# A change to a kernel

A Trainium2 kernel in raw Bass. Each change is traced through the code before it is run; then its result is given, and at the end why.

## The inputs

From the reference program:

~~~python
D_MODEL = 1024
BATCH = 1
SEQ = 256
DEPTH = 2
GRID_W = 64
CTX_LEN = 256
N_MIXERS = 2
N_ATTN_LAYERS = (DEPTH + 1) // 2
N_LRU_LAYERS = DEPTH // 2
HEAD_DIM = 64
N_HEADS = 16
N_KV_HEADS = 4
GROUP = N_HEADS // N_KV_HEADS
WINDOW = 128
ATTN_BLOCK = 128
ROPE_THETA = 10000.0
D_RNN = 1280
LRU_BLOCKS = 16
LRU_BLOCK_W = D_RNN // LRU_BLOCKS
CONV_W = 4
CONV_LEFT = 2
LRU_C = 8.0
N_EXPERTS = 64
TOP_K = 8
N_GROUPS = 8
TOPK_GROUPS = 4
D_EXPERT = 256
ROUTED_SCALE = 2.5
MOE_BLOCK = 128
RMS_EPS = 1e-6
kernel_name = 'hybrid_swa_sink_rglru_moe_dit'
~~~

The reference program's inputs, by name, type and shape:

~~~text
x: float32 [1, 256, 1024]
c: float32 [1, 1024]
ctx: float32 [1, 256, 1024]
c_ctx: float32 [1024]
ada_w: float32 [2, 1024, 6144]
ada_b: float32 [2, 6144]
norm1_g: float32 [2, 1024]
norm2_g: float32 [2, 1024]
attn_w_qkv: float32 [1, 1024, 1536]
attn_w_o: float32 [1, 1024, 1024]
attn_sink: float32 [1, 16]
lru_w_in: float32 [1, 1024, 2560]
lru_conv_w: float32 [1, 4, 1280]
lru_conv_b: float32 [1, 1280]
lru_wa: float32 [1, 2, 16, 80, 80]
lru_ba: float32 [1, 2, 1280]
lru_wx: float32 [1, 2, 16, 80, 80]
lru_bx: float32 [1, 2, 1280]
lru_lam: float32 [1, 2, 1280]
lru_w_out: float32 [1, 1280, 1024]
moe_router_w: float32 [2, 1024, 64]
moe_router_bias: float32 [2, 64]
moe_w_gate: float32 [2, 64, 1024, 256]
moe_w_up: float32 [2, 64, 1024, 256]
moe_w_down: float32 [2, 64, 256, 1024]
shared_w_gate: float32 [2, 1024, 256]
shared_w_up: float32 [2, 1024, 256]
shared_w_down: float32 [2, 256, 1024]
final_g: float32 [1024]
~~~

## The kernel

This version passes the check below. Parts that the changes do not touch are left out, as marked.

~~~python
import math
import concourse.bass as bass
from concourse import mybir
from contextlib import ExitStack
F32 = mybir.dt.float32
BF16 = mybir.dt.bfloat16
F32R = mybir.dt.float32r
I32 = mybir.dt.int32
U32 = mybir.dt.uint32
ALU = mybir.AluOpType
ACT = mybir.ActivationFunctionType
AX = mybir.AxisListType
P = 128
D = 1024
KD = D // P
SEQ = 256
CTX = 256
TOK = SEQ + CTX
LAT_TILES = SEQ // P
TILES = TOK // P
NMOD = 6
SH1, SC1, GATE1, SH2, SC2, GATE2 = range(NMOD)
EPS = 1e-6
GRID_W = 64
ROPE_THETA = 10000.0
HEADS = 16
KV = 4
GROUP = HEADS // KV
HD = 64
QD = HEADS * HD
# ... lines 31 to 33 left out
SCALE = HD ** -0.5
NEG = -1e30
RNN = 1280
# ... lines 37 to 42 left out
TOPK = 8
GROUPS = 8
PER_GROUP = EXPERTS // GROUPS
# ... lines 46 to 59 left out
FIELD = {}
# ... lines 61 to 65 left out
class Chain:
    def __init__(self, eng, sem):
        self.eng, self.sem, self.n = eng, sem, 0
# ... lines 69 to 74 left out
class Core:
    def __init__(self, nc, stack, ins, table, out):
        self.nc, self.stack, self.ins, self.out = nc, stack, ins, out
        self.table_dram = table
        self.mod_rows = nc.dram_tensor("mod_rows", (2, 2, NMOD * D), F32, kind="Internal").ap()
        self.h2_rows = nc.dram_tensor("h2_rows", (TOK, D), F32, kind="Internal").ap()
        self.y_rows = nc.dram_tensor("y_rows", (TOK * TOPK, D), F32, kind="Internal").ap()
        self.mod_layer = 0
        self.sems = []
    def sem(self, name):
        self.sems.append(self.nc.alloc_semaphore(name=name))
        return self.sems[-1]
# ... lines 87 to 92 left out
    def mod_slots(self, first, n):
        return self.mods[:, first:first + n, :] if first < 8 else self.mods_rest[:, first - 8:first - 8 + n, :]
    def mod(self, t, m):
        return self.mod_slots(MOD_SLOT[self.mod_layer][t // LAT_TILES][m], 1)[:, 0, :]
    def mod_source(self, layer, stream, a, b):
        rows = self.mod_rows[layer, stream, a * D:b * D]
        return rows.partition_broadcast(P).rearrange("p (m d) -> p m d", d=D)
# ... lines 100 to 186 stand in the diff
                dve.wait_ge(x_in, 48)
# ... lines 188 to 211 stand in the diff
        self.squared, self.rooted = g.sem(tag + "_squared"), g.sem(tag + "_rooted")
        self.steps, self.ready = g.sem(tag + "_steps"), g.sem(tag + "_ready")
    def act(self, act, t):
# ... lines 215 to 217 left out
        act.activation(g.root[:, t:t + 1], g.sumsq[:, t:t + 1], ACT.Sqrt, bias=g.eps[:, 0:1], scale=1.0 / D).then_inc(self.rooted, 1)
    def dve(self, dve, t):
        g, h = self.g, self.g.h[:, t, :]
        dve.wait_ge(self.rooted, t + 1)
        dve.reciprocal(g.rstd[:, t:t + 1], g.root[:, t:t + 1]).then_inc(self.steps, 1)
        dve.wait_ge(self.steps, 2 * t + 1 if self.shift else t + 1)
        rows = dve.scalar_tensor_tensor(h, g.x[:, t, :], g.rstd[:, t:t + 1], self.gain(t), ALU.mult, ALU.mult)
        if self.shift is None:
            rows.then_inc(self.ready, 1)
            return
        rows.then_inc(self.steps, 1)
        dve.wait_ge(self.steps, 2 * t + 2)
        dve.tensor_tensor(h, h, self.shift(t), ALU.add).then_inc(self.ready, 1)
def qkv_phase(g, qT, kT, v):
    nc, ins = g.nc, g.ins
    PAIRS = HEADS // 2
    CH = 256
    NCH = QKV // CH
    HALF_Q = QD // 2
    with ExitStack() as st:
        sb = lambda n, s, d=F32: st.enter_context(nc.sbuf_tensor(n, s, d))
        h_hi = sb("n1_h_hi", [P, KD, TOK], F32R)
        h_lo = sb("n1_h_lo", [P, KD, TOK], F32R)
        w_hi = sb("qkv_w_hi", [P, 2, KD, CH], F32R)
        w_lo = sb("qkv_w_lo", [P, 2, KD, CH], F32R)
# ... lines 243 to 248 stand in the diff
        w_first = [g.sem(f"qkv_w_first{m}") for m in range(WPARTS)]
        hturned, h_high, h_split, hi_s, lo_s = (g.sem("qkv_" + n) for n in ("hturned", "h_high", "h_split", "hi_s", "lo_s"))
# ... lines 251 to 254 left out
        BANKS = 3
        on_dve = lambda n: jobs[n][1] < LAT_TILES and jobs[n][0] < NCH - 1
# ... lines 257 to 262 stand in the diff
        with nc.Block() as block:
            @block.sync
            def _(sp):
                src = ins["attn_w_qkv"][0].rearrange("(p k) n -> p k n", k=KD)
                for n, (c, k0, k1) in enumerate(parts):
# ... lines 268 to 270 left out
                    if c < NCH - 2:
                        half, a = divmod(c, 2)
                        for s in range(2):
                            c0 = half * HALF_Q + s * (HALF_Q // 2) + a * (CH // 2)
                            sp.dma_start(w[:, c % 2, k0:k1, s * (CH // 2):(s + 1) * (CH // 2)],
                                         src[:, k0:k1, c0:c0 + CH // 2]).then_inc(done, 16)
                    else:
                        sp.dma_start(w[:, c % 2, k0:k1, :], src[:, k0:k1, c * CH:(c + 1) * CH]).then_inc(done, 16)
            def chunk_loaded(c):
                return 16 * sum((2 if b < NCH - 2 else 1) for b in range(1, c + 1) if b % 2 == c % 2)
            def turned_out(copy, m, done):
                kind, i = chunks[m]
                ps = g.ps[:, 6 + m % 2, :]
                if kind == "q":
                    copy(qT[:, i, :], ps).then_inc(done, 1)
                else:
                    copy(kT[0:HD, i, 0, :], ps[0:HD, :]).then_inc(done, 1)
# ... lines 288 to 323 left out
            def _(dve):
                chain = Chain(dve, chain_s)
                def rows_low(t):
                    for b in range(2):
                        dve.wait_ge(h_high, 2 * t + b + 1)
                        part = (slice(None), slice(4 * b, 4 * b + 4), slice(t * P, (t + 1) * P))
# ... lines 330 to 345 left out
                halves = lambda a: a.rearrange("p (h x s f) -> p h x s f", x=2, s=2, f=HD // 4)
                for n, (c, t) in enumerate(jobs):
# ... lines 348 to 352 left out
                    c0, s0 = (FIELD[f][0] + t * HD for f in ("rope_c", "rope_s"))
# ... lines 354 to 356 left out
                    chain.done(dve.tensor_tensor(heads(out), heads(ps), cos, ALU.mult))
                    for s in range(2):
                        last = chain.done(dve.tensor_tensor(halves(rot)[:, :, :, s, :], halves(ps)[:, :, :, 1 - s, :],
                                                            sin[:, None, :, s, :].to_broadcast([P, nh, 2, HD // 4]), ALU.mult))
# ... lines 361 to 366 stand in the diff
                    turned_out(dve.tensor_copy, m, turned_v)
# ... lines 368 to 373 stand in the diff
                    if t:
                        pe.wait_ge(h_split, 2 * t)
                    for k in range(KD):
                        last = pe.transpose(g.ps[:, k // 4, (k % 4) * P:(k % 4 + 1) * P], g.h[:, t, k::KD], g.ident)
                    last.then_inc(hturned, 1)
                turn_rows(0)
                for n, (c, t) in enumerate(jobs):
# ... lines 381 to 385 left out
                    for k in range(KD):
# ... lines 387 to 390 left out
                        tok = slice(t * P, (t + 1) * P)
                        for m, (h, wp) in enumerate(((h_hi, w_hi), (h_lo, w_hi), (h_hi, w_lo))):
                            cols = wp[:, c % 2, k, :]
                            if c < NCH - 2:
                                cols = cols.rearrange("p (s g d) -> p g s d", s=2, d=HD)
# ... lines 396 to 401 stand in the diff
                    if m >= 2:
                        pe.wait_ge(turned_a if m % 2 else turned_v, m // 2)
                    for t in range(TILES):
                        src = qk[:, t, (QD if kind == "k" else 0) + i * P:(QD if kind == "k" else 0) + (i + 1) * P]
                        last = pe.transpose(g.ps[:, 6 + m % 2, t * P:(t + 1) * P], src, g.ident)
                    last.then_inc(turned, 1)
def attention_phase(g, qT, kT, v, o):
    nc, ins = g.nc, g.ins
# ... lines 410 to 414 left out
    with ExitStack() as st:
        sb = lambda n, s, d=F32: st.enter_context(nc.sbuf_tensor(n, s, d))
# ... lines 417 to 427 left out
        HALF = HEADS // 2
        with nc.Block() as block:
            @block.sync
            def _(sp):
                sp.dma_start(sink[:], ins["attn_sink"][0].partition_broadcast(P)).then_inc(sink_in, 16)
# ... lines 433 to 479 left out
                def finish(n):
                    t, hs = n // 2, slice(n % 2 * HALF, (n % 2 + 1) * HALF)
                    dve.wait_ge(biased, HALF * (n + 1))
                    dve.tensor_tensor(sinkexp[:, t, hs], nbias[:, t, hs], sink[:, hs], ALU.add).then_inc(sink_arg, 1)
                    dve.wait_ge(sink_exp, n + 1)
                    dve.wait_ge(exped, HALF * (n + 1))
                    chain.link(dve.tensor_tensor(rowsum[:, t, hs], rowsum[:, t, hs], sinkexp[:, t, hs], ALU.add))
                    chain.link(dve.reciprocal(rowsum[:, t, hs], rowsum[:, t, hs]))
                    dve.wait_ge(mixed, HALF * (n + 1))
                    dve.tensor_tensor(o[:, t, n % 2 * 512:(n % 2 + 1) * 512].rearrange("p (h d) -> p h d", d=HD),
                                      g.ps[:, O_BANK + n % 2, :].rearrange("p (h d) -> p h d", d=HD),
                                      rowsum[:, t, hs, None].to_broadcast([P, HALF, HD]), ALU.mult).then_inc(o_evac, 1)
# ... lines 492 to 511 left out
            def _(act):
# ... lines 513 to 522 left out
                for u in range(len(units) + AHEAD):
                    if u < len(units):
# ... lines 525 to 530 left out
                        act.activation(prob[:, u % S_BANKS, k0:TOK], g.ps[:, u % S_BANKS, k0:TOK], ACT.Exp,
                                       bias=nbias[:, t, hd:hd + 1], scale=SCALE, accum_out=rowsum[:, t, hd:hd + 1]).then_inc(exped, 1)
                    if u >= LAG and (u - LAG) % 2 == 1 and u - LAG < len(units):
                        copy(u - LAG)
# ... lines 535 to 541 stand in the diff
        sb = lambda n, s, d=F32: st.enter_context(nc.sbuf_tensor(n, s, d))
# ... lines 543 to 549 stand in the diff
        w_ready = [g.sem(f"{tag}_w_ready{i}") for i in range(nk // WG)]
        turned, done, h_stored = g.sem(tag + "_turned"), g.sem(tag + "_done"), g.sem(tag + "_h_stored")
        hturned, hT_done = g.sem(tag + "_hturned"), g.sem(tag + "_hT_done")
        g.h_stored, g.h_stores = h_stored, tiles
        norm = NormRows(g, tag + "_n2", lambda t: g.mod(t, SH2), lambda t: g.mod(t, SC2))
# ... lines 555 to 568 stand in the diff
                    if rows > kp:
                        sp.wait_ge(padded[i % 2], i // 2 + 1)
                    sp.dma_start(w[0:kp, WG * i:WG * (i + 1), :], w_dram[:, WG * i:WG * (i + 1), :]).then_inc(w_ready[i], 16)
                for t in range(tiles):
                    sp.wait_ge(norm.ready, t + 1)
                    sp.dma_start(g.h2_rows[t * P:(t + 1) * P, :], g.h[:, t, :]).then_inc(h_stored, 16)
            @block.tensor
            def _(pe):
                def turn_rows(t):
                    pe.wait_ge(norm.ready, t + 1)
# ... lines 579 to 582 left out
                    last.then_inc(hturned, 1)
# ... lines 584 to 591 left out
                for t in range(tiles):
# ... lines 593 to 597 left out
                    for k in range(nk):
                        if t == 0 and k % WG == 0:
                            pe.wait_ge(w_ready[k // WG], 16)
                        for j in range(2):
# ... lines 602 to 607 stand in the diff
                turn_rows(tiles - 1)
            @block.scalar
            def _(act):
                for dst, stream, r0, r1 in late_mods:
                    act.dma_start(g.mod_slots(dst, r1 - r0), g.mod_source(g.mod_layer, stream, r0, r1)).then_inc(mod_in, 16)
                if src is not None:
# ... lines 614 to 617 left out
                def rows_turned(t):
                    act.wait_ge(hturned, t + 1)
# ... lines 620 to 622 left out
                for t in range(tiles):
                    act.wait_ge(added, t + 1)
# ... lines 625 to 630 left out
            def _(dve):
                if src is not None:
                    for t in range(tiles):
                        dve.wait_ge(turned, t + 1)
                        dve.tensor_copy(srcT[:, KD // 2:KD, t * P:(t + 1) * P],
                                        g.ps[:, 1, :].rearrange("p (k c) -> p k c", c=P)).then_inc(turned_v, 1)
                if rows > kp:
# ... lines 638 to 643 stand in the diff
                    dve.wait_ge(done, t + 1)
                    if t >= 2:
                        dve.wait_ge(added, t - 1)
                    y = g.ps[:, 4 + 2 * (t % 2):6 + 2 * (t % 2), :].rearrange("p a b -> p (a b)")
                    dve.tensor_tensor(gated[:, t % 2, :], y, g.mod(t, GATE1), ALU.mult).then_inc(gated_s, 1)
# ... lines 649 to 654 stand in the diff
        self.slot = sb(n + "slot", [P, tiles, EXPERTS])
        self.entry = sb(n + "entry", [P, tiles, EXPERTS, 3])
        self.expert = sb(n + "expert", [1, NBMAX], I32)
        self.count = sb(n + "count", [1, 1], I32)
class ExpertWeights:
    def __init__(self, g, sb, layer):
        ins, tag = g.ins, f"m{layer}_"
        self.wgu = sb(tag + "wgu", [P, 2, 2, KD, FE])
        self.wd = sb(tag + "wd", [P, 2, KF, D])
        self.wgu_in = [g.sem(f"{tag}wgu_in{q}") for q in range(2)]
        self.wd_in = [g.sem(f"{tag}wd_in{q}") for q in range(2)]
        self.gate_up_w = [ins[n][layer].rearrange("e (p k) f -> e p k f", k=KD) for n in ("moe_w_gate", "moe_w_up")]
        self.down_w = ins["moe_w_down"][layer].rearrange("e (p j) d -> e p j d", j=KF)
# ... lines 668 to 676 left out
class PairWeights:
    def __init__(self, g, sb, layer):
        ins, tag = g.ins, f"m{layer}_"
        self.wgu = sb(tag + "wgu", [P, 2, 2, KD, FE])
        self.wd = sb(tag + "wd", [P, 2, KF, D])
        self.gate_in, self.up_in, self.down_in = (g.sem(f"{tag}{n}_in") for n in ("gate", "up", "down"))
        self.gate_w, self.up_w = (ins[n][layer].rearrange("e (p k) f -> e p k f", k=KD) for n in ("moe_w_gate", "moe_w_up"))
        self.down_w = ins["moe_w_down"][layer].rearrange("e (p j) d -> e p j d", j=KF)
# ... lines 685 to 697 left out
def route_phase(g, layer, tiles, routes, weights):
    nc, ins = g.nc, g.ins
    tag = f"r{layer}"
    E, S = EXPERTS, slots_of(tiles)
    full = tiles * P // S
    with ExitStack() as st:
        sb = lambda n, s, d=F32: st.enter_context(nc.sbuf_tensor(f"{tag}_{n}", s, d))
        sem = lambda n: g.sem(f"{tag}_{n}")
# ... lines 706 to 713 left out
        gated = g.h[:, 2, :]
# ... lines 715 to 734 left out
        w_in, wgu_in, wd_in = sem("w_in"), sem("wgu_in"), sem("wd_in")
# ... lines 736 to 744 left out
            def _(sp):
                sp.dma_start(wr[:], ins["moe_router_w"][layer].rearrange("(p k) e -> p k e", k=KD)).then_inc(w_in, 16)
                sp.dma_start(rbias[:], ins["moe_router_bias"][layer].partition_broadcast(P)).then_inc(w_in, 16)
                sp.dma_start(wgu[:, 0, :, :], ins["shared_w_gate"][layer].rearrange("(p k) f -> p k f", k=KD)).then_inc(wgu_in, 16)
                sp.dma_start(wgu[:, 1, :, :], ins["shared_w_up"][layer].rearrange("(p k) f -> p k f", k=KD)).then_inc(wgu_in, 16)
                sp.dma_start(wd[:], ins["shared_w_down"][layer].rearrange("(p j) d -> p j d", j=KF)).then_inc(wd_in, 16)
                sp.wait_ge(g.h_stored, 16 * g.h_stores)
                weights.prefetch(sp)
# ... lines 753 to 807 left out
            def _(act):
                act.wait_ge(routed, 1)
                act.activation(score[:], g.ps[:, ROUTER, 0:tiles * E].rearrange("p (t e) -> p t e", e=E), ACT.Sigmoid).then_inc(scored, 1)
                for t in range(tiles):
                    act.wait_ge(gu_done, t + 1)
                    act.activation(act_g[:, t, :], g.ps[:, GU + t, 0:FE], ACT.Silu).then_inc(silued, 1)
                for t in range(tiles):
                    act.wait_ge(turned, t + 1)
                    if t >= 2:
                        act.wait_ge(y_done, t - 1)
                    act.activation(hidT[:, t % 2, :, :], g.ps[:, ROUTER, 0:FE].rearrange("p (j c) -> p j c", c=P), ACT.Copy).then_inc(hidT_s, 1)
# ... lines 819 to 906 left out
def expert_phase(g, layer, tiles, routes, weights):
    nc, ins = g.nc, g.ins
    tag = f"m{layer}"
    S = slots_of(tiles)
    last_token, last_row = tiles * P - 1, tiles * P * TOPK - 1
    with ExitStack() as st:
        sb = lambda n, s, d=F32: st.enter_context(nc.sbuf_tensor(f"{tag}_{n}", s, d))
        sem = lambda n: g.sem(f"{tag}_{n}")
# ... lines 915 to 1205 left out
def expert_pair_phase(g, layer, tiles, routes, weights):
    nc = g.nc
    tag = f"m{layer}"
    S = slots_of(tiles)
    last_token, last_row = tiles * P - 1, tiles * P * TOPK - 1
    half = (slice(0, S), slice(S, 2 * S))
    with ExitStack() as st:
        sb = lambda n, s, d=F32: st.enter_context(nc.sbuf_tensor(f"{tag}_{n}", s, d))
        sem = lambda n: g.sem(f"{tag}_{n}")
# ... lines 1215 to 1307 left out
                def project(i, a, loaded, done):
                    pe.wait_ge(loaded, 32 * i + 32)
                    pe.sem_inc(issue, 1)
                    for k in range(KD):
                        for s in range(2):
                            last = pe.matmul(g.ps[half[s], GU, a * FE:(a + 1) * FE], xT[:, k, half[s]], wgu[:, s, a, k, :],
                                             start=(k == 0), stop=(k == KD - 1))
                    last.then_inc(done, 1)
# ... lines 1316 to 1417 left out
def combine_phase(g, layer, tiles):
    nc = g.nc
    tag = f"c{layer}"
    H = D // 2
    jobs = [(t, h) for t in range(tiles) for h in range(2)]
    with ExitStack() as st:
        sb = lambda n, s, d=F32: st.enter_context(nc.sbuf_tensor(f"{tag}_{n}", s, d))
        rows = sb("rows", [P, 4, TOPK, H])
        total = sb("total", [P, 2, H])
        rows_in = [g.sem(f"{tag}_rows_in{q}") for q in range(4)]
        summed, pe_summed, scaled = g.sem(f"{tag}_summed"), g.sem(f"{tag}_pe_summed"), g.sem(f"{tag}_scaled")
        src = g.y_rows[0:tiles * P * TOPK, :].rearrange("(t p k) d -> t p k d", p=P, k=TOPK)
        added, mod_in, stored = g.sem(f"{tag}_added"), g.sem(f"{tag}_mod_in"), g.sem(f"{tag}_stored")
# ... lines 1431 to 1457 left out
            def _(pe):
                for t in range(tiles):
                    pe.wait_ge(rows_in[2 * (t % 2)], 16 * (t // 2 + 1))
                    if t >= 2:
                        pe.wait_ge(scaled, 2 * (t - 1))
                    for k in range(TOPK):
                        last = pe.matmul(g.ps[:, t % 2, :], g.ident, rows[:, 2 * (t % 2), k, :], start=(k == 0), stop=(k == TOPK - 1))
                    last.then_inc(pe_summed, 1)
            @block.scalar
            def _(act):
                for t in range(tiles):
                    act.wait_ge(added, 2 * (t + 1))
                    norm.act(act, t)
# ... lines 1471 to 1492 left out
BA, BX, LAM, CW, CB = 0, 2, 4, 6, 10
def lru_in_phase(g, par, uc, gate, hsum):
    nc, ins = g.nc, g.ins
    CH = 320
    CB_BLOCKS = CH // RW
# ... lines 1498 to 1500 left out
    with ExitStack() as st:
        sb = lambda n, s, d=F32: st.enter_context(nc.sbuf_tensor(n, s, d))
# ... lines 1503 to 1506 left out
        spare = g.mods[:].rearrange("p m d -> p (m d)")
# ... lines 1508 to 1512 left out
        w_ready = [g.sem(f"li_w_ready{q}") for q in range(2)]
        w_first = [g.sem(f"li_w_first{m}") for m in range(WPARTS)]
        hturned, h_high, h_split, hi_s, lo_s = (g.sem("li_" + n) for n in ("hturned", "h_high", "h_split", "hi_s", "lo_s"))
        par_in, par_turned, par_s = g.sem("li_par_in"), g.sem("li_par_turned"), g.sem("li_par_s")
        done, evac, turned, padded = g.sem("li_done"), g.sem("li_evac"), g.sem("li_turned"), g.sem("li_padded")
        padz, chain_s, conv, tap0 = g.sem("li_padz"), g.sem("li_chain"), g.sem("li_conv"), g.sem("li_tap0")
        order = list(range(RNN // CH, 2 * RNN // CH)) + list(range(RNN // CH))
        U = RNN // CH
# ... lines 1521 to 1531 left out
        with nc.Block() as block:
            @block.sync
            def _(sp):
                src = ins["lru_w_in"][0].rearrange("(p k) n -> p k n", k=KD)
                for n, (i, k0, k1) in enumerate(parts):
                    if i >= 2:
                        sp.wait_ge(lo_s, part_of(i - 2) + 1 if i > 2 else WPARTS)
                    sp.dma_start(w[:, i % 2, k0:k1, :], src[:, k0:k1, order[i] * CH:(order[i] + 1) * CH]).then_inc(
                        w_first[n] if i == 0 else w_ready[i % 2], 16)
            @block.gpsimd
            def _(pool):
                for i, name in enumerate(("lru_ba", "lru_bx", "lru_lam")):
                    pool.dma_start(praw[32 * i:32 * i + 32, 0, :], ins[name][0].rearrange("d (n c) -> (d n) c", c=RW)).then_inc(par_in, 16)
                pool.dma_start(praw[0:64, 1, :], ins["lru_conv_w"][0].rearrange("j (n c) -> (j n) c", c=RW)).then_inc(par_in, 16)
                pool.dma_start(praw[64:80, 1, :], ins["lru_conv_b"][0].rearrange("(n c) -> n c", c=RW)).then_inc(par_in, 16)
                pool.memset(upad, 0.0).then_inc(padz, 1)
                pool.wait_ge(padz, 1)
                pool.memset(uc[64:RP, :, :], 0.0).then_inc(padz, 1)
# ... lines 1550 to 1589 left out
            def _(act):
# ... lines 1591 to 1608 left out
                for n, (i, t) in enumerate(jobs):
# ... lines 1610 to 1618 left out
                    for m in blocks_after[n]:
# ... lines 1620 to 1625 left out
                        act.activation(uc[0:RW, m, :].rearrange("p (s c) -> p s c", s=2), upad[:, q, :, 0:SEQ], ACT.Identity,
                                       bias=col(CB, m), scale=col(CW, m)).then_inc(tap0, 1)
            @block.vector
            def _(dve):
                chain = Chain(dve, chain_s)
                def rows_low(t):
                    for b in range(2):
                        dve.wait_ge(h_high, 2 * t + b + 1)
                        part = (slice(None), slice(4 * b, 4 * b + 4), slice(t * P, (t + 1) * P))
# ... lines 1635 to 1664 left out
def lru_scan_phase(g, par, uc, gate, hsum):
    nc, ins = g.nc, g.ins
    IG = 4
    blocks = [(d, ch) for d in range(2) for ch in range(RB)]
# ... lines 1669 to 1675 stand in the diff
        wa = sb("wa", [RP, 2 * RB, RW])
# ... lines 1677 to 1679 left out
        r = g.mods[0:RW, :, :].rearrange("p m d -> p (m d)").rearrange("p (n c) -> p n c", c=TOK)[:, 0:SLOTS, :]
# ... lines 1681 to 1685 left out
        back = g.h[0:RW, 3, 2 * CTX:D].rearrange("p (b c) -> p b c", c=SEQ)
        w_in, wa_padded = [sem("w_in0"), sem("w_in1")], sem("wa_padded")
        w_done, zs, ln_s, chain_s = sem("w_done"), sem("zs"), sem("ln_s"), sem("chain")
# ... lines 1689 to 1694 stand in the diff
                for d in range(2):
                    for dst, name, zeroed in ((wa, "lru_wa", wa_padded), (wx, "lru_wx", padded)):
# ... lines 1697 to 1702 stand in the diff
                    if ch == 0:
                        pe.wait_ge(w_in[d], 32)
                    if j >= GB:
                        pe.wait_ge(sig, 2 * (j - GB + 1))
# ... lines 1707 to 1713 stand in the diff
                            c0 = (n % 2) * SEQ + t * P
                            last = pe.transpose(g.ps[0:RW, m, c0:c0 + P], gate[:, t, n * RW:(n + 1) * RW], g.ident)
                    last.then_inc(gturned, 1)
            @block.scalar
            def _(act):
# ... lines 1719 to 1723 left out
                def sigmoids(gi):
                    for j in groups[gi]:
# ... lines 1726 to 1730 left out
                        act.activation(r[:, j % SLOTS, :], g.ps[0:RW, 2 * (j % GB), :], ACT.Sigmoid, bias=col(BA)).then_inc(sig, 1)
                        if j >= IG:
                            act.wait_ge(bus, j - IG + 1)
                        act.activation(ig[:, j % IG, :], g.ps[0:RW, 2 * (j % GB) + 1, :], ACT.Sigmoid, bias=col(BX)).then_inc(sig, 1)
# ... lines 1735 to 1754 left out
            def _(pool):
                for n, t in enumerate((wx, hsum)):
                    pool.memset(t[64:RP, :, :], 0.0).then_inc(padded, 1)
                    pool.wait_ge(padded, n + 1)
                for j in range(len(blocks)):
                    n = j % SLOTS
                    pool.wait_ge(exps, 2 * j + 1)
                    if j >= 2:
                        pool.wait_ge(omts, j - 1)
                    pool.tensor_tensor(sq[:, j % 2, :], a[:, n, :], a[:, n, :], ALU.mult).then_inc(sqs, 1)
            @block.vector
            def _(dve):
# ... lines 1767 to 1785 left out
                def inputs(gi):
                    for j in groups[gi]:
                        dve.wait_ge(sig, 2 * j + 2)
                        dve.tensor_tensor(bu[:, j % SLOTS, :], ig[:, j % IG, :], uc[0:RW, blocks[j][1], :], ALU.mult).then_inc(bus, 1)
                def complements(gi):
                    for j in groups[gi]:
                        dve.wait_ge(exps, 2 * j + 2)
                        dve.wait_ge(sqs, j + 1)
                        dve.scalar_tensor_tensor(r[:, j % SLOTS, :], sq[:, j % 2, :], 1.0, r[:, j % SLOTS, :], ALU.add, ALU.mult).then_inc(omts, 1)
                def recur(gi):
                    for j in groups[gi]:
# ... lines 1797 to 1801 left out
                        lat, ctx = slice(0, SEQ), slice(SEQ, TOK)
                        if d == 0:
                            chain.link(dve.tensor_tensor_scan(hc[:, j % 2, :], A[:, ctx], B[:, ctx], 0.0, ALU.mult, ALU.add))
                            dve.tensor_tensor_scan(hsum[0:RW, ch, :], A[:, lat], B[:, lat], hc[:, j % 2, CTX - 1:CTX], ALU.mult, ALU.add).then_inc(scans, 1)
                        else:
                            rev = lambda v: v[:, ::-1]
                            chain.link(dve.tensor_tensor_scan(rev(hc[:, j % 2, :]), rev(A[:, ctx]), rev(B[:, ctx]), 0.0, ALU.mult, ALU.add))
                            chain.link(dve.tensor_tensor_scan(rev(back[:, j % 2, :]), rev(A[:, lat]), rev(B[:, lat]), hc[:, j % 2, 0:1], ALU.mult, ALU.add))
                            dve.tensor_tensor(hsum[0:RW, ch, :], hsum[0:RW, ch, :], back[:, j % 2, :], ALU.add).then_inc(scans, 1)
                inputs(0)
                for gi in range(len(groups)):
                    complements(gi)
# ... lines 1814 to 1819 stand in the diff
                    both = hsum[0:RW, 2 * m:2 * m + 2, :]
                    dve.tensor_tensor(both, both, g.ps[0:RW, m, :].rearrange("p (n c) -> p n c", n=2), ALU.mult).then_inc(gated, 1)
def backbone(nc, ins, table, out):
    with ExitStack() as stack:
        g = Core(nc, stack, ins, table, out)
        sb = lambda n, s, d=F32: stack.enter_context(nc.sbuf_tensor(n, s, d))
        g.table = sb("table", [P, TABLE_W])
        g.x = sb("x_stream", [P, TILES, D])
        g.ident_bf, g.before_bf, g.ones_bf = (sb(n, [P, P], BF16) for n in ("ident_bf", "before_bf", "ones_bf"))
        g.mask_bf = sb("mask_bf", [P, LAT_TILES * SEQ], BF16)
# ... lines 1830 to 1835 stand in the diff
        g.sumsq, g.root, g.rstd = (sb(n, [P, TILES]) for n in ("sumsq", "root", "rstd"))
        g.mods = sb("mods", [P, 8, D])
        with ExitStack() as layer:
            g.mods_rest = layer.enter_context(nc.sbuf_tensor("mods_rest", [P, 4, D], F32))
            ada_phase(g)
            turned = ExitStack()
            with ExitStack() as att:
                sb = lambda n, s, d=F32: att.enter_context(nc.sbuf_tensor(n, s, d))
                qT = sb("qT", [P, HEADS // 2, TOK])
                kT = sb("kT", [P, KV // 2, 2, TOK])
                v = sb("v", [P, TILES, KVD])
                qkv_phase(g, qT, kT, v)
# ... lines 1848 to 1854 stand in the diff
                route_phase(g, 0, TILES, routes, weights)
# ... lines 1856 to 1859 left out
        with ExitStack() as layer:
# ... lines 1861 to 1905 left out
    for layer, tiles in enumerate((TILES, LAT_TILES)):
# ... lines 1907 to 1913 left out
    row = (tok // GRID_W).astype(f)[:, None] * inv
# ... lines 1915 to 1921 left out
def kernel(**inputs):
# ... lines 1923 to 1927 left out
    arrays, ins = {}, {}
    for name in _INS:
        a = _np.ascontiguousarray(inputs[name])
        arrays[f"in_{name}"] = a
        ins[name] = nc.dram_tensor(f"in_{name}", a.shape, _mybir.dt.from_np(a.dtype), kind="ExternalInput").ap()
    arrays["in_table"] = shape_table()
    table = nc.dram_tensor("in_table", arrays["in_table"].shape, F32, kind="ExternalInput").ap()
# ... lines 1935 to 1938 left out
~~~

## The check

Each version is built for the chip and then run in the instruction-level simulator with its race detector on. The run must end, and the outputs must be finite and agree with the reference within bounds. A version can fail by a data race, a semaphore race, a deadlock, NaN or inf, wrong values, a read of memory that it has not written, or a refusal by the build. The simulator fills memory that was never written with NaN and refuses most reads of bytes that still belong to an earlier tile.

## Change 1, to the kernel above

~~~diff
--- before.py
+++ after.py
@@ -100,87 +100,113 @@
     def field(self, name, rows=P):
         a, b = FIELD[name]
         return self.table[0:rows, a:b]
+class AdaGroups:
+    W = 2 * D
+    TILES = 4
+    def __init__(self, g, tag, groups, bank, w, row, gains):
+        self.g, self.groups, self.bank, self.bufs = g, groups, bank, len(w)
+        self.count = len(groups) * KD
+        self.w, self.row, self.gains = w, row, gains
+        bufs = self.bufs
+        self.w_in = [g.sem(f"{tag}_w_in{i}") for i in range(bufs)]
+        self.small, self.used, self.added = g.sem(tag + "_small"), g.sem(tag + "_used"), g.sem(tag + "_added")
+        self.ready, self.stored = g.sem(tag + "_ready"), g.sem(tag + "_stored")
+    def scaled(self, n):
+        part = self.groups[n][1]
+        return {0: (slice(64, 128), "norm1_g", 2), 2: (slice(0, 64), "norm2_g", 0)}.get(part)
+    def smalls(self):
+        return sum(4 + (2 if self.scaled(n) else 0) for n in range(len(self.groups)))
+    def load_small(self, q):
+        ins = self.g.ins
+        for n, (layer, part) in enumerate(self.groups):
+            for j in range(self.TILES):
+                c0 = part * self.W + j * 512
+                q.dma_start(self.row[32 * j:32 * j + 32, n, :], ins["ada_b"][layer, c0:c0 + 512].partition_broadcast(32)).then_inc(self.small, 16)
+            if self.scaled(n):
+                _, name, first = self.scaled(n)
+                for j in range(2):
+                    rows = slice(32 * (first + j), 32 * (first + j) + 32)
+                    q.dma_start(self.gains[rows, :], ins[name][layer, j * 512:j * 512 + 512].partition_broadcast(32)).then_inc(self.small, 16)
+    def load(self, q, m):
+        n, k = divmod(m, KD)
+        layer, part = self.groups[n]
+        if m >= self.bufs:
+            q.wait_ge(self.used, m - self.bufs + 1)
+        src = self.g.ins["ada_w"][layer].rearrange("(p k) n -> p k n", k=KD)[:, k, part * self.W:(part + 1) * self.W]
+        q.dma_start(self.w[m % self.bufs], src).then_inc(self.w_in[m % self.bufs], 16)
+    def project(self, pe, m):
+        n, k = divmod(m, KD)
+        if k == 0 and n:
+            pe.wait_ge(self.added, n)
+        pe.wait_ge(self.w_in[m % self.bufs], 16 * (m // self.bufs + 1))
+        for j in range(self.TILES):
+            last = pe.matmul(self.g.ps[32 * j:32 * j + 32, self.bank, :], self.g.cs[:, k, :], self.w[m % self.bufs][:, j * 512:(j + 1) * 512],
+                             start=(k == 0), stop=(k == KD - 1))
+        last.then_inc(self.used, 1)
+    def finish(self, dve, n):
+        dve.wait_ge(self.small, 16 * self.smalls())
+        dve.wait_ge(self.used, KD * (n + 1))
+        dve.tensor_tensor(self.row[:, n, :], self.g.ps[:, self.bank, :], self.row[:, n, :], ALU.add).then_inc(self.added, 1)
+        dve.wait_ge(self.added, n + 1)
+        if self.scaled(n):
+            r = self.scaled(n)[0]
+            dve.scalar_tensor_tensor(self.row[r, n, :], self.row[r, n, :], 1.0, self.gains[r, :], ALU.add, ALU.mult).then_inc(self.ready, 1)
+        else:
+            dve.sem_inc(self.ready, 1)
+    def store(self, q, n):
+        layer, part = self.groups[n]
+        q.wait_ge(self.ready, n + 1)
+        for s in range(2):
+            for j in range(self.TILES):
+                c0 = part * self.W + j * 512
+                q.dma_start(self.g.mod_rows[layer, s:s + 1, c0:c0 + 512], self.row[32 * j + s:32 * j + s + 1, n, :]).then_inc(self.stored, 16)
+    def wait_stored(self, q, n):
+        q.wait_ge(self.stored, 16 * 2 * self.TILES * (n + 1))
 def ada_phase(g):
     nc, ins = g.nc, g.ins
-    HALF = NMOD * D // 2
-    BUFS = 4
-    NB = HALF // 512
     with ExitStack() as st:
         sb = lambda n, s, d=F32: st.enter_context(nc.sbuf_tensor(n, s, d))
-        wbuf = sb("ada_wbuf", [P, BUFS, HALF])
         craw = sb("ada_craw", [P, 2, KD])
-        cs = sb("ada_cs", [P, KD, 2])
-        row = sb("ada_row", [2, 2, HALF])
-        bias = sb("ada_bias", [2, 2, HALF])
-        gains = sb("ada_gains", [2, 2, D])
-        w_ready = [g.sem(f"ada_w_ready{i}") for i in range(BUFS)]
-        small = [g.sem(f"ada_small{i}") for i in range(2)]
-        c_ready, c_silu, used, bank_done = g.sem("ada_c_ready"), g.sem("ada_c_silu"), g.sem("ada_used"), g.sem("ada_bank_done")
-        evac, row_ready, mod_in = g.sem("ada_evac"), g.sem("ada_row_ready"), g.sem("mod_in0")
-        stored, x_in, consts = g.sem("ada_stored"), g.sem("x_in"), g.sem("consts")
-        tiles = [(l, h, k) for l in range(2) for h in range(2) for k in range(KD)]
-        halves = [(l, h) for l in range(2) for h in range(2)]
-        part = lambda h: slice(h * HALF, (h + 1) * HALF)
+        wbuf, arow, again = sb("ada0_w", [P, KD, 2 * D]), sb("ada0_row", [P, 1, 512]), sb("ada0_gains", [P, 512])
+        ada = AdaGroups(g, "ada0", [(0, 0)], 0, [wbuf[:, m, :] for m in range(KD)], arow, again)
+        c_ready, c_silu, cs_clear = g.sem("ada_c_ready"), g.sem("ada_c_silu"), g.sem("ada_cs_clear")
+        mod_in, x_in, consts = g.sem("mod_in0"), g.sem("x_in"), g.sem("consts")
         norm = NormRows(g, "n1", lambda t: g.mod(t, SH1), lambda t: g.mod(t, SC1))
         with nc.Block() as block:
             @block.sync
             def _(sp):
                 sp.dma_start(craw[:, 0, :], ins["c"].rearrange("o (p k) -> p (o k)", k=KD)).then_inc(c_ready, 16)
                 sp.dma_start(craw[:, 1, :], ins["c_ctx"].rearrange("(p k) -> p k", k=KD)).then_inc(c_ready, 16)
-                for n, (l, h, k) in enumerate(tiles):
-                    if n >= BUFS:
-                        half, chunk = divmod(n - BUFS, KD)
-                        if chunk == KD - 1:
-                            sp.wait_ge(bank_done, NB * (half + 1))
-                        else:
-                            sp.wait_ge(used, (KD - 1) * half + chunk + 1)
-                    src = ins["ada_w"][l].rearrange("(p k) n -> p k n", k=KD)[:, k, part(h)]
-                    sp.dma_start(wbuf[:, n % BUFS, :], src).then_inc(w_ready[n % BUFS], 16)
+                for m in range(ada.count):
+                    ada.load(sp, m)
+                ada.store(sp, 0)
+                ada.wait_stored(sp, 0)
+                for stream in range(2):
+                    sp.dma_start(g.mod_slots(2 * stream, 2), g.mod_source(0, stream, SH1, SC1 + 1)).then_inc(mod_in, 16)
             @block.gpsimd
             def _(pool):
+                ada.load_small(pool)
+                pool.dma_start(g.x[:, 0:LAT_TILES, :], ins["x"][0].rearrange("(t p) d -> p t d", p=P)).then_inc(x_in, 16)
+                pool.dma_start(g.x[:, LAT_TILES:TILES, :], ins["ctx"][0].rearrange("(t p) d -> p t d", p=P)).then_inc(x_in, 16)
                 pool.dma_start(g.table[:], g.table_dram).then_inc(x_in, 16)
-                for n, (l, h) in enumerate(halves):
-                    if n == 2:
-                        pool.dma_start(g.x[:, 0:LAT_TILES, :], ins["x"][0].rearrange("(t p) d -> p t d", p=P)).then_inc(x_in, 16)
-                        pool.dma_start(g.x[:, LAT_TILES:TILES, :], ins["ctx"][0].rearrange("(t p) d -> p t d", p=P)).then_inc(x_in, 16)
-                    if n >= 2:
-                        pool.wait_ge(row_ready, n - 1)
-                    pool.dma_start(bias[:, n % 2, :], ins["ada_b"][l, part(h)].partition_broadcast(2)).then_inc(small[n % 2], 16)
-                    pool.dma_start(gains[:, n % 2, :], ins["norm2_g" if h else "norm1_g"][l].partition_broadcast(2)).then_inc(small[n % 2], 16)
             @block.scalar
             def _(act):
                 act.wait_ge(c_ready, 32)
+                act.wait_ge(cs_clear, 1)
                 for s in range(2):
-                    act.activation(cs[:, :, s], craw[:, s, :], ACT.Silu).then_inc(c_silu, 1)
+                    act.activation(g.cs[:, :, s], craw[:, s, :], ACT.Silu).then_inc(c_silu, 1)
                 act.wait_ge(consts, 1)
                 act.wait_ge(x_in, 48)
                 for t in range(TILES):
                     norm.act(act, t)
-                for n, (l, h) in enumerate(halves):
-                    act.wait_ge(row_ready, n + 1)
-                    act.dma_start(g.mod_rows[l, :, part(h)], row[:, n % 2, :]).then_inc(stored, 16)
-                    if l == 0:
-                        act.wait_ge(stored, 16 * (n + 1))
-                        for dst, stream, a, b in MOD_LOADS[h]:
-                            act.dma_start(g.mod_slots(dst, b - a), g.mod_source(0, stream, a, b)).then_inc(mod_in, 16)
-                act.wait_ge(stored, 16 * len(halves))
-                act.wait_ge(mod_in, 16 * (len(MOD_LOADS[0]) + len(MOD_LOADS[1])))
             @block.tensor
             def _(pe):
                 pe.wait_ge(c_silu, 2)
-                for n, (l, h, k) in enumerate(tiles):
-                    pe.wait_ge(w_ready[n % BUFS], 16 * (n // BUFS + 1))
-                    for j in range(NB):
-                        if k == 0 and n:
-                            pe.wait_ge(evac, NB * (n // KD - 1) + j + 1)
-                        last = pe.matmul(g.ps[0:2, j, :], cs[:, k, :], wbuf[:, n % BUFS, j * 512:(j + 1) * 512],
-                                         start=(k == 0), stop=(k == KD - 1))
-                        if k == KD - 1:
-                            last.then_inc(bank_done, 1)
-                    if k < KD - 1:
-                        last.then_inc(used, 1)
+                for m in range(ada.count):
+                    ada.project(pe, m)
             @block.vector
             def _(dve):
+                dve.memset(g.cs[:], 0.0).then_inc(cs_clear, 1)
                 dve.memset(g.eps[:], EPS).then_inc(consts, 1)
                 dve.memset(g.ones_bf[:], 1.0)
                 dve.memset(g.ones[:], 1.0)
@@ -188,24 +214,12 @@
                 dve.tensor_copy(g.ident_bf[:], g.ident)
                 dve.tensor_copy(g.mask_bf[:], g.field("mask"))
                 dve.tensor_copy(g.before_bf[:], g.field("before"))
-                for n in range(len(halves)):
-                    dve.wait_ge(small[n % 2], 32 * (n // 2 + 1))
-                    if n >= 2:
-                        dve.wait_ge(stored, 16 * (n - 1))
-                    for j in range(NB):
-                        cols = slice(j * 512, (j + 1) * 512)
-                        dve.wait_ge(bank_done, NB * n + j + 1)
-                        dve.tensor_tensor(row[:, n % 2, cols], g.ps[0:2, j, :], bias[:, n % 2, cols], ALU.add).then_inc(evac, 1)
-                    dve.wait_ge(evac, NB * (n + 1))
-                    r = row[:, n % 2, D:2 * D]
-                    dve.scalar_tensor_tensor(r, r, 1.0, gains[:, n % 2, :], ALU.add, ALU.mult).then_inc(row_ready, 1)
-                    if n == 1:
-                        dve.wait_ge(mod_in, 16 * (len(MOD_LOADS[0]) + len(MOD_LOADS[1])))
-                        for t in range(TILES):
-                            norm.dve(dve, t)
-MOD_LOADS = [[(0, 0, 0, 3), (5, 1, 0, 3)], [(3, 0, 3, 5), (8, 0, 5, 6), (9, 1, 3, 6)]]
+                ada.finish(dve, 0)
+                dve.wait_ge(mod_in, 32)
+                for t in range(TILES):
+                    norm.dve(dve, t)
 MOD_LOADS1 = [(0, 0, 0, 2), (6, 1, 0, 2), (2, 0, 2, 6)]
-MOD_SLOT = [([0, 1, 2, 3, 4, 8], [5, 6, 7, 9, 10, 11]), ([0, 1, 2, 3, 4, 5], [6, 7])]
+MOD_SLOT = [([0, 1, 4, 5, 8, 9], [2, 3, 6, 7, 10, 11]), ([0, 1, 2, 3, 4, 5], [6, 7])]
 class NormRows:
     def __init__(self, g, tag, shift, gain):
         self.g, self.shift, self.gain = g, shift, gain
@@ -243,6 +257,10 @@
         w = qT[:].rearrange("p m c -> p (m c)").rearrange("p (q k c) -> p q k c", q=2, c=CH)
         qk = sb("qk", [P, TILES, QD + KVD])
         rot = g.h[:, 0, 0:CH]
+        wide = lambda a: a.rearrange("p m d -> p (m d)")
+        ada = AdaGroups(g, "ada1", [(0, 1), (0, 2)], 5, [wide(g.mods[:, 0:2, :]), wide(g.mods[:, 2:4, :]), wide(g.h[:, 2:4, :])],
+                        g.h[:, 1, :].rearrange("p (n c) -> p n c", c=512), g.h[:, 0, 512:1024])
+        g.mod_in = g.sem("mod_in1")
         w_ready = [g.sem(f"qkv_w_ready{q}") for q in range(2)]
         WPARTS = 4
         KW = KD // WPARTS
@@ -257,6 +275,7 @@
         count = lambda n, dve: sum(on_dve(m) == dve for m in range(n + 1))
         parts = [(0, m * KW, (m + 1) * KW) for m in range(WPARTS)] + [(c, 0, KD) for c in range(1, NCH)]
         part_of = lambda c: WPARTS + c - 1
+        ada_after = {4 + m: m for m in range(ada.count)}
         chunks = [("q", m) for m in range(PAIRS)] + [("k", m) for m in range(KV // 2)]
         def evacuated(eng, n):
             eng.wait_ge(evac_v if on_dve(n) else evac_a, count(n, on_dve(n)))
@@ -361,6 +380,9 @@
                     dve.wait_ge(chain_s, last)
                     dve.tensor_tensor(out, out, rot, ALU.add).then_inc(evac_v, 1)
                     dve.wait_ge(evac_v, count(n, True))
+                    if n == 4 + KD + 4:
+                        ada.finish(dve, 0)
+                ada.finish(dve, 1)
                 dve.wait_ge(kz, 1)
                 for m in range(0, len(chunks), 2):
                     dve.wait_ge(turned, m + 1)
@@ -368,6 +390,15 @@
             @block.gpsimd
             def _(pool):
                 pool.memset(kT[:], 0.0).then_inc(kz, 1)
+                pool.wait_ge(hturned, TILES)
+                ada.load_small(pool)
+                for m in range(ada.count):
+                    ada.load(pool, m)
+                for n in range(2):
+                    ada.store(pool, n)
+                    ada.wait_stored(pool, n)
+                    for stream in range(2):
+                        pool.dma_start(g.mod_slots(4 + 4 * n + 2 * stream, 2), g.mod_source(0, stream, 2 + 2 * n, 4 + 2 * n)).then_inc(g.mod_in, 16)
             @block.tensor
             def _(pe):
                 def turn_rows(t):
@@ -396,6 +427,8 @@
                             last = pe.matmul(g.ps[:, 2 + n % BANKS, 0:CH], h[:, k, tok], cols,
                                              start=(k == 0 and m == 0), stop=(k == KD - 1 and m == 2))
                     last.then_inc(projected, 1)
+                    if n in ada_after:
+                        ada.project(pe, ada_after[n])
                 pe.wait_ge(evac_a, count(len(jobs) - 1, False))
                 pe.wait_ge(evac_v, count(len(jobs) - 1, True))
                 for m, (kind, i) in enumerate(chunks):
@@ -535,7 +568,7 @@
                     if u % HALF == 4 and u >= HALF and u < len(units):
                         sink_terms(u // HALF - 1)
                 sink_terms(len(units) // HALF - 1)
-def project_phase(g, tag, w_dram, kp, nk, tiles, srcT=None, src=None):
+def project_phase(g, tag, w_dram, kp, nk, tiles, srcT=None, src=None, spare=None):
     rows = kp if srcT is None else srcT.shape[0]
     nc = g.nc
     with ExitStack() as st:
@@ -543,7 +576,7 @@
         w = sb(tag + "_w", [rows, nk, D])
         if srcT is None:
             srcT = sb(tag + "_srcT", [P, KD, tiles * P])
-        gated = sb(tag + "_gated", [P, 2, D])
+        gated = src[:, 0:2, :] if src is not None else sb(tag + "_gated", [P, 2, D])
         WG = 2
         late_mods = MOD_LOADS1[2:] if g.mod_layer else []
         mod_in = g.sem(tag + "_mod_in")
@@ -555,14 +588,26 @@
         turned_a, turned_v = g.sem(tag + "_turned_act"), g.sem(tag + "_turned_dve")
         gated_s, added = g.sem(tag + "_gated_s"), g.sem(tag + "_added")
         padded = [g.sem(f"{tag}_padded{i}") for i in range(2)]
+        ada = None
+        if spare:
+            qs, ks, vs = spare
+            bufs = [qs[:, 4 * m:4 * m + 4, :].rearrange("p m c -> p (m c)") for m in range(2)] + [ks[:].rearrange("p a b c -> p (a b c)")]
+            ada = AdaGroups(g, "ada2", [(1, 0)], 2, bufs, vs[:, 0:2, :].rearrange("p a b -> p (a b)")[:, None, :],
+                            vs[:, 2:4, :].rearrange("p a b -> p (a b)"))
         with nc.Block() as block:
             def pad(eng, first):
                 for i in range(first, nk // WG, 2):
                     eng.memset(w[64:rows, WG * i:WG * (i + 1), :], 0.0).then_inc(padded[first], 1)
-            if rows > kp:
-                @block.gpsimd
-                def _(pool):
+            @block.gpsimd
+            def _(pool):
+                if rows > kp:
                     pad(pool, 1)
+                if ada:
+                    ada.load_small(pool)
+                    for m in range(ada.count):
+                        ada.load(pool, m)
+                    ada.store(pool, 0)
+                    ada.wait_stored(pool, 0)
             @block.sync
             def _(sp):
                 for i in range(nk // WG):
@@ -602,6 +647,9 @@
                             last = pe.matmul(g.ps[:, 4 + 2 * (t % 2) + j, :], srcT[:, k, t * P:(t + 1) * P],
                                              w[:, k, j * 512:(j + 1) * 512], start=(k == 0), stop=(k == nk - 1))
                     last.then_inc(done, 1)
+                    if ada:
+                        for m in range(2 * t, 2 * t + 2):
+                            ada.project(pe, m)
                     if t >= 2:
                         turn_rows(t - 2)
                 turn_rows(tiles - 2)
@@ -638,6 +686,8 @@
                     pad(dve, 0)
                 if late_mods:
                     dve.wait_ge(mod_in, 16 * len(late_mods))
+                else:
+                    dve.wait_ge(g.mod_in, 64)
                 for t in range(tiles):
                     if t:
                         norm.dve(dve, t - 1)
@@ -649,6 +699,8 @@
                     dve.wait_ge(gated_s, t + 1)
                     dve.tensor_tensor(g.x[:, t, :], g.x[:, t, :], gated[:, t % 2, :], ALU.add).then_inc(added, 1)
                 norm.dve(dve, tiles - 1)
+                if ada:
+                    ada.finish(dve, 0)
 class Routes:
     def __init__(self, sb, layer, tiles):
         n = f"l{layer}_"
@@ -1669,7 +1721,7 @@
     sizes = (4,) * 7 + (2, 2)
     groups = [range(sum(sizes[:i]), sum(sizes[:i + 1])) for i in range(len(sizes))]
     SLOTS = 2 * max(sizes)
-    GB = 4
+    GB = 3
     with ExitStack() as st:
         sb = lambda n, s, d=F32: st.enter_context(nc.sbuf_tensor("ls_" + n, s, d))
         sem = lambda n: g.sem("ls_" + n)
@@ -1689,6 +1741,9 @@
         rates, sig, bus, exps, sqs, omts, roots, scans = (sem(n) for n in ("rates", "sig", "bus", "exps", "sqs", "omts", "roots", "scans"))
         gturned, gated, acts, padded = sem("gturned"), sem("gated"), sem("acts"), sem("padded")
         lam = par[:, LAM * RB:(LAM + 2) * RB]
+        arow, again = sb("ada_row", [P, 2, 512]), sb("ada_gains", [P, 512])
+        bufs = [part.rearrange("p m d -> p (m d)") for part in (g.mods[:, 4:6, :], g.mods[:, 6:8, :], g.x[:, LAT_TILES:TILES, :])]
+        ada = AdaGroups(g, "ada3", [(1, 1), (1, 2)], 7, bufs, arow, again)
         with nc.Block() as block:
             @block.sync
             def _(sp):
@@ -1697,6 +1752,12 @@
                         if d == 0:
                             sp.wait_ge(zeroed, 1)
                         sp.dma_start(dst[0:RW, d * RB:(d + 1) * RB, :], ins[name][0, d].rearrange("n c f -> c n f")).then_inc(w_in[d], 16)
+                ada.load_small(sp)
+                for m in range(ada.count):
+                    ada.load(sp, m)
+                for n in range(2):
+                    ada.store(sp, n)
+                ada.wait_stored(sp, 1)
             @block.tensor
             def _(pe):
                 for j, (d, ch) in enumerate(blocks):
@@ -1707,7 +1768,10 @@
                     b = 2 * (j % GB)
                     pe.matmul(g.ps[0:RW, b, :], wa[:, d * RB + ch, :], uc[:, ch, :], start=True, stop=True)
                     pe.matmul(g.ps[0:RW, b + 1, :], wx[:, d * RB + ch, :], uc[:, ch, :], start=True, stop=True).then_inc(w_done, 1)
+                    if j % 2:
+                        ada.project(pe, j // 2)
                 pe.wait_ge(sig, 2 * len(blocks))
+                pe.wait_ge(ada.added, 2)
                 for m in range(RB // 2):
                     for n in (2 * m, 2 * m + 1):
                         for t in range(LAT_TILES):
@@ -1814,6 +1878,9 @@
                     if gi + 1 < len(groups):
                         inputs(gi + 1)
                     recur(gi)
+                    if gi == 5:
+                        ada.finish(dve, 0)
+                ada.finish(dve, 1)
                 dve.wait_ge(scans, len(blocks))
                 for m in range(RB // 2):
                     dve.wait_ge(gturned, m + 1)
@@ -1830,6 +1897,7 @@
         g.ones = sb("ones", [P, P])
         g.eps = sb("eps", [P, 1])
         g.ps = stack.enter_context(nc.psum_tensor("ps", [P, 8, 512], F32))
+        g.cs = sb("c_silu", [P, KD, 32])
         g.ident = g.field("ident")
         g.h = sb("h", [P, TILES, D])
         g.junk = sb("squares", [P, D], BF16)
@@ -1848,7 +1916,7 @@
                 o = sb("o", [P, TILES, QD])
                 attention_phase(g, qT, kT, v, o)
                 g.turned_rows(turned, "hT0", TILES)
-                project_phase(g, "ao", ins["attn_w_o"][0].rearrange("(p k) n -> p k n", k=KD), P, KD, TILES, src=o)
+                project_phase(g, "ao", ins["attn_w_o"][0].rearrange("(p k) n -> p k n", k=KD), P, KD, TILES, src=o, spare=(qT, kT, v))
             with ExitStack() as moe:
                 sb = lambda n, s, d=F32: moe.enter_context(nc.sbuf_tensor(n, s, d))
                 routes, weights = Routes(sb, 0, TILES), ExpertWeights(g, sb, 0)
~~~

### Trace

1. Hunks in order.
 - AdaGroups: new class. Weight buffers `w`, `row`, `gains`, one PSUM bank, semaphores w_in, small, used, added, ready, stored.
 - ada_phase: group (0,0) only, bank 0, 8 buffers, `g.cs` [128,8,32], `mod_in` reaching 32.
 - MOD_SLOT: layer 0 renumbered.
 - qkv_phase: "ada1", groups (0,1),(0,2), bank 5, 3 buffers in `g.mods` 0:4 and `g.h` 2:4, row in `g.h` 1, gains in half of `g.h` 0; `ada_after`; DVE `finish`; Pool loads, stores and mod loads.
 - project_phase: `gated` now in `src`; "ada2" group (1,0), bank 2, buffers in qT, kT, v; wait on `g.mod_in` 64.
 - lru_scan_phase: GB 4 to 3, "ada3" groups (1,1),(1,2), bank 7, `arow`, `again`, `ada.added` wait.
 - backbone: `c_silu`, `spare=(qT, kT, v)`.

2. AdaGroups arithmetic. Part 0 covers columns 0..2047, so j=2,3 hold SC1: rows 64:128 with norm1_g, first=2. Part 2 starts at 4096, so j=0,1 hold SC2: rows 0:64 with norm2_g. Part 1 (GATE1, SH2) has no scaling. The parts match the SH1..GATE2 order. Each matmul has 32 stationary columns and writes partitions 32j..32j+31; per the Trainium skill's PSUM page `first_mm` clears only the bank in the quadrants written, so four k=0 matmuls at j=0..3 do not disturb one another. Stream s lands on partition 32j+s, which is what `store` reads.

3. Who writes the other 30 columns of `g.cs`? `dve.memset(g.cs[:], 0.0).then_inc(cs_clear, 1)` does, and ACT waits `cs_clear` 1 before the two Silu writes; PE waits `c_silu` 2. No NaN enters from there.

4. ada_phase loops. m=0..7 with 8 buffers: no `used` wait, each PE wait is w_in[m] 16. `smalls()` = 6, so DVE waits 96, and six DMAs inc 16 each. DVE adds, `added`=1, waits it, scales, `ready`=1. SP stores 8 DMAs, waits 128, then two mod loads give 32, the value DVE waits for. Slots 0,1 and 2,3 match MOD_SLOT [0,1,...] and [2,3,...]. `x_in` gets three DMAs, 48. This phase ends.

5. qkv memory. Could Pool's loads overwrite live `g.h` rows? `pool.wait_ge(hturned, TILES)` needs the last transpose of all four row tiles, so the transposes no longer read `g.h`. `rot` is `g.h[:, 0, 0:CH]`, columns 0..255; gains take 512..1023. `g.mods` 0:4 was last read by the norm in the prior block. Bank 5 lies beside 2..4 (jobs), 0..1 (turning) and 6..7 (final turning). These accesses are disjoint.

6. qkv loads. 16 loads over 3 buffers: m=3 waits used 1, m=15 waits used 13. PE waits w_in[m%3] at 16*(m//3+1). `smalls()` = 4+6 = 10, wait 160. The load chain runs as long as PE keeps projecting.

7. qkv order on PE. `ada_after = {4 + m: m for m in range(ada.count)}`, count 16, so n=4 runs m=0, n=11 runs m=7, n=12 runs m=8, n=19 runs m=15. Jobs number 6 chunks times 4 tiles = 24, so all sixteen fit. In `project`, `if k == 0 and n: pe.wait_ge(self.added, n)`: m=8 gives divmod(8,8) = (1,0), so after the matmuls of job 12 PE waits `added` >= 1.

8. Who raises `added` to 1? Only `finish(dve, 0)`, placed under `if n == 4 + KD + 4:`, that is n == 16, after `dve.wait_ge(evac_v, count(n, True))` of job 16. Is DVE able to reach it while PE sits after job 12? Job 16's evacuation multiplies its PSUM tile `ps`, which the job-16 matmuls produce; both engines enumerate the same `jobs`. The DVE wait on `projected` is in lines left out, but `last.then_inc(projected, 1)` for jobs 13..16 comes after the blocked wait in PE's stream. With PE stopped, `projected` stays at 13 and job 16 needs 17.

9. Can another path release it? `used` is 8 after m=7 at job 11, so `finish`'s own wait would be satisfied, but the call is not reached. The second call, `ada.finish(dve, 1)`, stands after the loop, later still. Pool does not touch `added`. If job 16 were not a DVE job, the call would be skipped or no earlier, since n=16 is still past 12. The cycle is PE (after job 12) -> `added` -> DVE job 16 -> `projected` 17 -> PE. It closes on every schedule.

10. Project phase, briefly. Is `gated` over `o` rows 0:2 safe? DVE's own loop waits `turned` t+1 for every t before any gated write, so all source transposes are complete. Buffers in qT give 4*512 = 2048 columns, kT 2*2*512 = 2048, v halves 512 each. PE runs m=2t,2t+1, t=0..3, eight in all; one group, so no `added` wait. Whether row turning uses bank 2 lies in omitted lines. `g.mod_in` gets four DMAs, 64, as waited.

11. lru_scan. GB=3 uses banks 0..5, leaving 7 for ada. `if j % 2: ada.project(pe, j // 2)`: m=8 falls at j=17 and waits `added` 1. DVE calls `finish(0)` after gi==5, which follows `inputs(6)` needing `sig` up to j=27; before that `inputs(4)` needs j=18 and 19, whose matmuls stand behind the blocked wait. The same cycle exists here. m=7 at j=15 would have satisfied `used` 8 by then. Whether the 6 KiB of `arow` and `again` fit, and whether omitted views use `g.mods` 4:8, cannot be told.

12. Weighing. The deadlock in qkv_phase is certain by the printed indices (12 against 16) and is met before project_phase and lru_scan, where a second one waits. Space and hidden bank use remain possible but unsupported. The first phase shows no race or unwritten read. The forecast is a hang with PE on `added` and DVE on the projection of a later job.

Verdict before the run: it deadlocks (chance of passing: 3 in 100).

### Result

The version deadlocked.

~~~text
DeadlockException: Deadlock detected!
simulate(): machine quiescent with 11 timeline(s) still parked — deadlock:
  Core 0: PE waits for DVE, DVE waits for PE.
  The program has branches, so an instruction said to be still to come may never run.
  Core 0: PE is stuck at I-918 (EventSemaphore, just before kernel.py:143): ada1_added (Sem128) is 0 and must be >= 1. DVE I-404 (TensorTensor, kernel.py:149) would add 1, but comes 11 instructions after I-387, where DVE is stuck; 1 more instruction would add to it.
  Core 0: DVE is stuck at I-387 (TensorTensor, kernel.py:376): qkv_projected (Sem143) is 13 and must be >= 14. PE I-948 (Matmult, kernel.py:427) would add 1, but comes 29 instructions after I-918, where PE is stuck; 10 more instructions would add to it.
  Core 0: PL is stuck at I-465 (DMACopy, kernel.py:136): ada1_used (Sem127) is 8 and must be >= 9. PE I-922 (Matmult, kernel.py:143) would add 1, but comes 4 instructions after I-918, where PE is stuck; 7 more instructions would add to it.
~~~

## Trying a fix

Steps 7 to 9 found it: PE at I-918 needs `ada1_added` 1 after job 12, while DVE at I-387 needs `qkv_projected` 14 before I-404. Moving `m=8` to job 16 breaks the cycle; 16 to 23 still exist. Step 11's twin needs `finish` before `inputs(4)`.

~~~diff
--- before.py
+++ after.py
@@ -276,5 +276,5 @@
         parts = [(0, m * KW, (m + 1) * KW) for m in range(WPARTS)] + [(c, 0, KD) for c in range(1, NCH)]
         part_of = lambda c: WPARTS + c - 1
-        ada_after = {4 + m: m for m in range(ada.count)}
+        ada_after = {4 + m + 4 * (m // KD): m for m in range(ada.count)}
         chunks = [("q", m) for m in range(PAIRS)] + [("k", m) for m in range(KV // 2)]
         def evacuated(eng, n):
@@ -1879,5 +1879,5 @@
                         inputs(gi + 1)
                     recur(gi)
-                    if gi == 5:
+                    if gi == 2:
                         ada.finish(dve, 0)
                 ada.finish(dve, 1)
~~~

PE now waits for `added` after job 16, whose matmuls let DVE reach `finish(0)`, and `m=15` follows job 23, the last. In the scan, `finish(0)` follows `inputs(3)`, which needs only block 15, so block 17 can go on. Still open are ScalarE's left-out order, bank 2 in the project phase and the left-out users of the borrowed buffers; any of them may show a second fault. Chance of passing: 72 in 100.

The patched version passed the check.

The run confirms that both phases end under the patched order; it was not run on a chip. The `gi == 2` hunk was not tried alone, so its need rests on the recount, and on ScalarE's wait for each block's matmuls, which is in left-out lines. The patch cures the cycles and keeps every projection. The second group in `qkv_phase` starts four jobs later, its last piece after job 23, the last job. The other `AdaGroups` users, "ada0" and "ada2", have one group each and need no mend.

## Why change 1 failed

The rule, from the code and the message: an in-order engine's wait must be met by increments that need nothing that the same engine issues after that wait. Before the change, `ada_phase` kept it: of PE's work, DVE's `evac` increments needed only matmuls that PE had already issued. DVE's other waits before them, on `x_in`, `small`, `stored`, `mod_in`, its own earlier `evac` increments and the norm, needed no later matmul either. The Trainium skill's page on debugging hangs lists unsatisfiable semaphore waits as a cause of hangs, so a chip would hang too (not run).

The trace in hindsight. The trace's forecast of a deadlock was right. Steps 7 and 8 decided it. Step 9's chain "DVE job 16 -> `projected` 17" is a true dependency, but it is not where DVE stops: DVE already stops at job 13. Step 8's wait on `projected` rested on left-out lines, and the message confirms it. The second fault, in step 11, was not reached by the failing run, but it recounts. The patched version does not have it, since `finish` follows gi 2, needing inputs only to j=15. Its pass settles, for the checker, the doubts on space and on `g.mods` 4:8 in step 11 and on bank 2 in step 10.

To carry over. When work is interleaved into two in-order engine streams by loop index, compare the index at which one waits with the index at which the other posts, and check that the poster needs nothing the waiter issues later. Here the `finish(dve, 0)` that each second group's first projection waits for had to be reachable with only the work that PE issues before that wait.
